# A change to a kernel

A Trainium2 kernel in raw Bass. Each change is traced through the code before it is run; then its result is given, and at the end why.

## The inputs

From the reference program:

~~~python
D_MODEL = 1024
BATCH = 1
SEQ = 1024
DEPTH = 2
CTX_LEN = 256
GRID_W = 64
NORM_EPS = 1e-6
MLSTM_WIDTH = 512
MLSTM_HEADS = 4
MLSTM_HEAD_DIM = MLSTM_WIDTH // MLSTM_HEADS
MLSTM_CHUNK = 64
RWKV_WIDTH = 512
RWKV_HEAD_DIM = 64
RWKV_HEADS = RWKV_WIDTH // RWKV_HEAD_DIM
RWKV_DECAY_LORA = 64
RWKV_ICLR_LORA = 64
RWKV_LN_EPS = 64e-5
HGRN_WIDTH = 512
HGRN_HEADS = 4
HGRN_CHUNK = 32
HYENA_WIDTH = 512
HYENA_BANDS = 16
HYENA_POS_DIM = 1 + 2 * HYENA_BANDS
HYENA_FILTER_HIDDEN = 64
HYENA_SIN_FREQ = 1.0
HYENA_FAST_DECAY = 0.3
HYENA_SLOW_DECAY = 1.5
HYENA_TARGET = 1e-2
HYENA_MOD_SHIFT = 0.05
EVEN_SPLITS = (MLSTM_WIDTH,) * 5 + (4 * MLSTM_HEADS,) + (RWKV_WIDTH,) * 4 + (2 * RWKV_DECAY_LORA, 2 * RWKV_ICLR_LORA)
EVEN_IN = sum(EVEN_SPLITS)
ODD_SPLITS = (HGRN_WIDTH,) * 5 + (HYENA_WIDTH,) * 4
ODD_IN = sum(ODD_SPLITS)
MIX_WIDTH_EVEN = MLSTM_WIDTH + RWKV_WIDTH
MIX_WIDTH_ODD = HGRN_WIDTH + HYENA_WIDTH
kernel_name = 'hybrid_mlstm_rwkv7_hgrn2_hyena_dit'
~~~

The reference program's inputs, by name, type and shape:

~~~text
x: float32 [1, 1024, 1024]
c: float32 [1, 1024]
ctx: float32 [1, 256, 1024]
c_ctx: float32 [1024]
l0_norm_g: float32 [1024]
l0_mod_w: float32 [1024, 3072]
l0_mod_b: float32 [3072]
l0_w_in: float32 [1024, 4880]
l0_w_out: float32 [1024, 1024]
l0_mlstm_conv_w: float32 [3, 1024]
l0_mlstm_gate_b: float32 [16]
l0_mlstm_norm_g: float32 [512]
l0_rwkv_mu: float32 [3, 512]
l0_rwkv_w0: float32 [2, 512]
l0_rwkv_w_up: float32 [2, 64, 512]
l0_rwkv_a0: float32 [2, 512]
l0_rwkv_a_up: float32 [2, 64, 512]
l0_rwkv_k_k: float32 [512]
l0_rwkv_k_a: float32 [512]
l0_rwkv_r_k: float32 [8, 64]
l0_rwkv_ln_w: float32 [512]
l0_rwkv_ln_b: float32 [512]
hgrn_lower_bounds: float32 [2, 512]
l1_norm_g: float32 [1024]
l1_mod_w: float32 [1024, 3072]
l1_mod_b: float32 [3072]
l1_w_in: float32 [1024, 4608]
l1_w_out: float32 [1024, 1024]
l1_hgrn_norm_g: float32 [512]
l1_hyena_short_w: float32 [3, 1536]
l1_hyena_short_b: float32 [1536]
l1_hyena_w1: float32 [33, 64]
l1_hyena_b1: float32 [64]
l1_hyena_w2: float32 [64, 64]
l1_hyena_b2: float32 [64]
l1_hyena_w3: float32 [64, 1024]
l1_hyena_bias: float32 [512]
final_norm_g: float32 [1024]
~~~

## The kernel

This version passes the check below. Parts that the changes do not touch are left out, as marked.

~~~python
from contextlib import ExitStack
import numpy as np
import concourse.bass as bass
from concourse import mybir
F32 = mybir.dt.float32
U32 = mybir.dt.uint32
ALU = mybir.AluOpType
ACT = mybir.ActivationFunctionType
AX = mybir.AxisListType
P = 128
D = 1024
KT = D // P
CTX, LAT = 256, 1024
TOK = CTX + LAT
TILES = TOK // P
CTX_TILES = CTX // P
W = 512
WT = W // P
GRID_W = 64
GRID_H = LAT // GRID_W
EPS = 1e-6
GROUPS = ((0, 256), (256, 512), (768, 512))
BANK = 512
M_HEADS, M_CHUNK = 4, 128
R_HEADS, R_DIM, R_CHUNK = 8, 64, 64
R_LN_EPS = 64e-5
GATE_ROWS = 36
def columns(spec):
    at, where = 0, {}
# ... lines 30 to 56 left out
            r = d * M_HEADS + h
            a[32 * d + h, 2 * P + r * P:2 * P + (r + 1) * P] = 1
    return a
class Program:
    SEMAPHORES_KEPT_FREE = 40
    def __init__(self, nc, ctx, dram):
        self.nc, self.ctx, self.dram = nc, ctx, dram
        scratch = lambda name, shape: nc.dram_tensor(f"scratch_{name}", shape, F32).ap()
        self.scratch = {"mix": scratch("mix", [KT, P, TOK]), "spill": scratch("spill", [4, WT, P, TOK]),
# ... lines 66 to 72 stand in the diff
        self.psum = ctx.enter_context(nc.psum_tensor("psum", [P, 8, BANK], F32))
        self.consts = self.keep("consts", [P, N_CONSTS])
        self.params = self.keep("params", [P, N_PARAMS])
        self.silu = self.keep("silu", [P, KT, 2])
    def keep(self, name, shape, dtype=F32):
        return self.ctx.enter_context(self.nc.sbuf_tensor(name, shape, dtype))
    def begin_stage(self):
        self.stages += 1
        if self.free < self.SEMAPHORES_KEPT_FREE:
# ... lines 82 to 89 left out
    def semaphores(self, name, n):
        return [self.semaphore(f"{name}{i}") for i in range(n)]
    def const(self, name, rows=P):
        at, width = CONSTS[name]
        return self.consts[0:rows, at:at + width]
    def param(self, name, i, rows=P):
        at = PARAMS[name][0] + i
        return self.params[0:rows, at:at + 1]
# ... lines 98 to 106 left out
def stage_modulated_norm(p, x, hT, ahead):
    nc = p.nc
    SLOTS, GROUPS_OF_ROWS, LATE_TILES = 4, 4, 3
    MOD, TURNED = 0, 6
    p.begin_stage()
    weight_loaded = p.semaphores("mod_weight_loaded", SLOTS)
# ... lines 113 to 120 left out
    x_loaded = p.semaphores("norm_x_loaded", SLOTS)
# ... lines 122 to 126 left out
    turned = p.semaphore("norm_turned")
# ... lines 128 to 135 left out
    with ExitStack() as local:
        sb = lambda name, shape: local.enter_context(nc.sbuf_tensor(name, shape, F32))
        weight = sb("mod_weight", [P, SLOTS, 2 * D])
        silu = p.silu
        bias, rows = sb("mod_bias", [P, BANK]), sb("mod_rows", [P, BANK])
# ... lines 141 to 144 left out
        with nc.Block() as block:
            @block.sync
            def _(sp):
                def load_x(i):
                    if i >= SLOTS:
                        sp.wait_ge(turned, i - SLOTS + 1)
                    sp.dma_start(xt[:, i % SLOTS, :], x(i)).then_inc(x_loaded[i % SLOTS], 16)
                def load_weight(k):
                    if k >= SLOTS:
                        sp.wait_ge(products_ready, k - SLOTS + 1)
                    sp.dma_start(weight[:, k % SLOTS, :], mod_w[:, k, 0:2 * D]).then_inc(weight_loaded[k % SLOTS], 16)
# ... lines 156 to 165 left out
                sp.dma_start(ahead, p.dram["l0_w_in"].rearrange("(k p) n -> p k n", p=P)[:, :, 0:W]).then_inc(ahead_loaded, 16)
                sp.wait_ge(ahead_loaded, 16)
            @block.tensor
            def _(pe):
                def shift_and_scale(k):
                    pe.wait_ge(weight_loaded[k % SLOTS], 16 * (k // SLOTS + 1))
                    for g in range(GROUPS_OF_ROWS):
                        last = nc.tensor.matmul(p.psum[group_rows(g), MOD, :], silu[:, k, :], weight[:, k % SLOTS, g * BANK:(g + 1) * BANK],
                                                start=(k == 0), stop=(k == KT - 1))
                    last.then_inc(products_ready, 1)
                def turn(i):
# ... lines 177 to 182 left out
                    last.then_inc(turned, 1)
# ... lines 184 to 214 left out
            def _(dve):
# ... lines 216 to 224 left out
                def copy(i):
                    dve.wait_ge(turned, i + 1)
# ... lines 227 to 235 left out
                nc.vector.memset(rows[:, :], 0.0).then_inc(cleared, 1)
# ... lines 237 to 249 left out
                cols = p.psum[:, MOD + 1, :].rearrange("p (c m) -> p c m", m=P)
# ... lines 251 to 269 left out
def stage_project(p, name, hT, w_dram, jobs, finish={}, silu={}, store={}, loads=(), save=None, lower={}, ahead=None, gate=None):
    nc = p.nc
    SLOTS = 2
    BANKS = 7 if gate else 8
# ... lines 274 to 278 left out
    gate_weight_loaded = p.semaphores("project_gate_weight_loaded", GATE_SLOTS)
# ... lines 280 to 285 left out
    stored = p.semaphores("project_stored", WT)
    side_loaded = p.semaphore("project_side_loaded")
    saved = p.semaphore("project_saved")
    weight_loaded = p.semaphores("project_weight_loaded", SLOTS)
    products_ready = p.semaphore("project_products_ready")
    copied = p.semaphore("project_copied")
    w_view = w_dram.rearrange("(k p) n -> p k n", p=P)
# ... lines 293 to 312 left out
    with ExitStack() as local:
        weight = local.enter_context(nc.sbuf_tensor(f"project_weight_{name}", [P, SLOTS, KT, W], F32))
        with nc.Block() as block:
            @block.sync
            def _(sp):
                for b, (col, width, *_) in enumerate(jobs):
# ... lines 319 to 325 left out
                    sp.dma_start(weight[:, slot, :, 0:width], src).then_inc(weight_loaded[slot], 16)
            @block.tensor
            def _(pe):
# ... lines 329 to 336 left out
                for b, job in enumerate(jobs):
                    slot = (b - early) % SLOTS
                    if b >= early:
                        pe.wait_ge(weight_loaded[slot], 16 * ((b - early) // SLOTS + 1))
                    for rows, n, operands, _ in units(job):
                        if u >= BANKS:
                            pe.wait_ge(copied, u - BANKS + 1)
# ... lines 344 to 394 left out
                                nc.vector.tensor_tensor(gate["rows"][group_rows(g), :], p.psum[group_rows(g), BANKS, :],
                                                        gate["bias"][group_rows(g), :], ALU.add).then_inc(gate_rows, 1)
            @block.gpsimd
            def _(pool):
                if gate:
# ... lines 400 to 403 left out
                    for k in range(KT):
                        if k >= GATE_SLOTS:
                            pool.wait_ge(gate_products, k - GATE_SLOTS + 1)
                        nc.gpsimd.dma_start(gate["weight"][:, k % GATE_SLOTS, :], mod_w[:, k, 2 * D:3 * D]).then_inc(gate_weight_loaded[k % GATE_SLOTS], 16)
                    for g in range(GATE_GROUPS):
                        pool.wait_ge(gate_rows, g + 1)
                        nc.gpsimd.dma_start(gate["dram"][:, g * BANK:(g + 1) * BANK], gate["rows"][group_rows(g), :]).then_inc(gate_stored, 16)
# ... lines 411 to 431 left out
def conv3(nc, then, dst, src, taps):
    before, here, after = taps
    then(nc.vector.tensor_scalar(dst, src, here, None, ALU.mult))
    for a, n in ((0, CTX), (CTX, LAT)):
# ... lines 436 to 447 left out
        last = p.nc.tensor.transpose(p.psum[:, bank, h * P:(h + 1) * P], y[:, t, h * P:(h + 1) * P], p.const("ident"))
# ... lines 449 to 458 left out
def stage_turn_back(p, y, tiles, scale, shift, factor, mix, first, offset=0, turn=turned_tile):
    nc = p.nc
    p.begin_stage()
    turned = p.semaphore("back_turned")
# ... lines 463 to 465 left out
    with ExitStack() as local:
        mixT = local.enter_context(nc.sbuf_tensor(f"back_mixT{first}_{len(tiles)}", [P, WT, TOK], F32))
        with nc.Block() as block:
            @block.tensor
            def _(pe):
                for i, t in enumerate(tiles):
                    if i >= 8:
                        pe.wait_ge(copied, WT * (i - 7))
                    turn(p, y, t, i % 8).then_inc(turned, 1)
            @block.scalar
            def _(act):
                for i, t in enumerate(tiles):
                    act.wait_ge(turned, i + 1)
# ... lines 479 to 483 left out
            def _(pool):
                if factor is not None:
                    for i, t in enumerate(tiles):
# ... lines 487 to 497 left out
R_CHUNKS = TOK // R_CHUNK
# ... lines 499 to 501 left out
M_IN = 5 * W + 4 * M_HEADS
R_MASKS = (4 + 1 + R_LEVELS + 1) * R_CHUNK
def const_rwkv():
    C = R_CHUNK
    s, t = np.arange(C)[:, None], np.arange(C)[None]
    out = []
    for d in range(2):
        before = (s < t) if d == 0 else (s > t)
        upto = (s <= t) if d == 0 else (s >= t)
        cols = [before, upto, upto, before, before.T]
        for n in range(R_LEVELS):
            added = before & ((s >> (n + 1)) == (t >> (n + 1))) & ((s >> n) != (t >> n))
            cols += [added]
        cols += [s == t]
        rows = np.tile(np.concatenate(cols, axis=1), (2, 1))
        pairs_of_tokens = before & ((s >> 1) == (t >> 1))
        for q in range(2):
            rows[q * C:(q + 1) * C, 3 * C * q:3 * C * q + C] = pairs_of_tokens
        out.append(rows)
# ... lines 521 to 530 left out
    made = p.semaphore("taps_made")
    at = PARAMS["r_mu"][0]
    with nc.Block() as block:
        @block.vector
        def _(dve):
            mu = p.params[:, at:at + 12]
            nc.vector.tensor_scalar(taps[:, 0, :], mu, 0.5, None, ALU.mult).then_inc(made, 1)
            nc.vector.tensor_scalar(taps[:, 1, :], mu, -1.0, 1.0, ALU.mult, ALU.add).then_inc(made, 1)
            mix_at = PARAMS["r_k_a"][0]
            nc.vector.tensor_scalar(mix_k[:, :], p.params[:, mix_at:mix_at + WT], -1.0, 1.0, ALU.mult, ALU.add).then_inc(made, 1)
# ... lines 541 to 555 stand in the diff
             for d, c in enumerate(pair)]
    N = len(steps)
# ... lines 558 to 564 stand in the diff
    col = lambda n, c, d: cols[:, n, c, 32 * d:32 * d + H]
    CONVERTED, GATED = 3 * WT, 4 * WT
    pieces = [M_IN + j * P for j in range(GATED)] + [M_IN + 4 * W, M_IN + 4 * W + P]
    units = [(q, g) for q in range(len(pieces)) for g in range(len(GROUPS))]
    passes = {256: 4, 512: 8}
    ends = np.cumsum([passes[GROUPS[g][1]] for _, g in units]).tolist()
    BEATS = GATE_BEATS + STEP_BEATS * N
    due = [4 * (m + 1) if m < GATE_BEATS else
           4 * GATE_BEATS + (ends[-1] - 4 * GATE_BEATS) * (m + 1 - GATE_BEATS) // (STEP_BEATS * N) for m in range(BEATS)]
    ends_in = [min(m for m in range(BEATS) if due[m] >= end) for end in ends]
    with ExitStack() as local:
        sb = lambda name, shape: local.enter_context(nc.sbuf_tensor("m_" + name, shape, F32))
        weight = sb("fill_weight", [P, PIECES, KT, P])
        raw, shifted = sb("fill_raw", [P, 2, TOK]), sb("fill_shifted", [P, TOK])
        carry, small = sb("carry", [R, TILES]), sb("small", [R, 3, TILES])
        junk = sb("junk", [P, P])
        rows_of = lambda a, n: a[0:R, n * TOK:(n + 1) * TOK]
# ... lines 582 to 588 left out
            a = work[:, place[0] - size:place[0]]
            if len(shape) == 2:
                return a.rearrange("p (h n) -> p h n", n=shape[1])
            return a.rearrange("p (b h n) -> p b h n", b=shape[0], n=shape[2])
        state, decayed, num = (part_of_work(2, H, P + 1) for _ in range(3))
        capped, weights, keys = (part_of_work(2, H, C) for _ in range(3))
        den = part_of_work(2, 3, H)
        chunked = lambda a: a.rearrange("r (c t) -> r c t", t=M_CHUNK)
        with nc.Block() as block:
# ... lines 598 to 607 stand in the diff
                def fill():
                    for f, (q, g) in enumerate(units):
                        at, width = GROUPS[g]
                        if g == 0:
                            pe.wait_ge(weight_loaded[q % PIECES], 16 * (q // PIECES + 1))
                        if f >= BANKS:
                            pe.wait_ge(sig["fill_copied"], f - BANKS + 1)
                        for k in range(KT):
                            last = nc.tensor.matmul(p.psum[:, FILL + f % BANKS, 0:width], weight[:, q % PIECES, k, :], hT[:, k, at:at + width],
# ... lines 617 to 622 left out
                def fill_to(beat):
                    while done[0] < due[beat]:
                        next(filling)
                        done[0] += 1
                def turn_gates():
                    pe.wait_ge(sig["exps_ready"], 4)
                    for n, row in enumerate((key_log, query_scale, peak, key_scale)):
                        for c in range(TILES):
                            last = nc.tensor.transpose(p.psum[:, n, c * R:(c + 1) * R], row[:, c * P:(c + 1) * P],
                                                       p.const("ident")[0:R, 0:R])
                        last.then_inc(sig["turned"], 1)
                    for r in range(2 * H):
# ... lines 635 to 651 stand in the diff
                        pe.wait_ge(sig["state_ready"], i)
                    for h in range(H):
                        last = nc.tensor.transpose(turned_bank[:, h * P:(h + 1) * P], kT[:, h, c * C:(c + 1) * C], p.const("ident"))
                    last.then_inc(sig["keys_turned"], 1)
                def scores(i):
                    d, c = steps[i]
                    tokens = slice(c * C, (c + 1) * C)
                    if i:
                        pe.wait_ge(sig["weighted"], i)
                    for h in range(H):
                        last = nc.tensor.matmul(p.psum[:, SCORES, h * C:(h + 1) * C], kT[:, h, tokens], qT[:, h, tokens],
                                                start=True, stop=True)
                    last.then_inc(sig["scores_ready"], 1)
                def across(i):
                    d, c = steps[i]
# ... lines 667 to 669 left out
                    for h in range(H):
                        last = nc.tensor.matmul(head_of(SHARED, h), qT[:, h, c * C:(c + 1) * C], state[:, d, h, :], start=True, stop=True)
                    last.then_inc(sig["across_ready"], 1)
                def inside(i):
                    d, c = steps[i]
                    pe.wait_ge(sig["weighted"], i + 1)
                    if i:
                        pe.wait_ge(sig["summed"], i)
                    for h in range(H):
                        last = nc.tensor.matmul(head_of(INSIDE, h), weights[:, i % 2, h, :], v_aug[:, c, h, :], start=True, stop=True)
                    last.then_inc(sig["inside_ready"], 1)
                def update(i):
                    d, c = steps[i]
                    pe.wait_ge(sig["scaled"], i + 1)
                    for h in range(H):
# ... lines 685 to 694 stand in the diff
                    turn_keys(i)
# ... lines 696 to 703 stand in the diff
                    inside(i)
                    fill_to(beat + 4)
                    update(i)
                    fill_to(beat + 5)
                    beat += STEP_BEATS
            @block.scalar
            def _(act):
                copied = [0]
                def copy_fill(f):
                    q, g = units[f]
                    at, width = GROUPS[g]
# ... lines 715 to 721 left out
                    nc.scalar.activation(dst, p.psum[:, FILL + f % BANKS, 0:width],
                                         ACT.Tanh if q == GATED else ACT.Copy).then_inc(sig["fill_copied"], 1)
                    if g == len(GROUPS) - 1 and CONVERTED <= q < GATED:
                        act.wait_ge(sig["fill_copied"], f + 1)
                        nc.scalar.activation(raw[:, q % 2, :], raw[:, q % 2, :], ACT.Silu).then_inc(sig["opened"], 1)
                def copy_fills(beat):
                    while copied[0] < len(units) and ends_in[copied[0]] < beat:
                        copy_fill(copied[0])
                        copied[0] += 1
                def take_weights(i):
                    act.wait_ge(sig["capped"], H * (i + 1))
                    if i >= 2:
                        act.wait_ge(sig["inside_ready"], i - 1)
                    nc.scalar.activation(weights[:, i % 2], capped[:, i % 2], ACT.Exp).then_inc(sig["weights_exp"], 1)
                def scale_keys(i):
                    d, c = steps[i]
# ... lines 738 to 740 left out
                    for h in range(H):
                        nc.scalar.activation(keys[:, i % 2, h, :], turned_bank[:, h * P:(h + 1) * P], ACT.Copy,
                                             scale=cols[:, 3, c, 32 * d + h:32 * d + h + 1]).then_inc(sig["keys_ready"], 1)
                def decay_state(i):
                    d, c = steps[i]
# ... lines 746 to 756 left out
                        if squares_before(i) + h:
                            act.wait_ge(sig["squared"], squares_before(i) + h)
                        nc.scalar.activation(junk[:, :], y[:, c, h * P:(h + 1) * P], ACT.Square,
                                             accum_out=sums[:, c, h:h + 1]).then_inc(sig["squared"], 1)
                act.wait_ge(sig["biased"], 1)
                nc.scalar.activation(soft_t, gate_f, ACT.Abs).then_inc(sig["soft"], 1)
                act.wait_ge(sig["soft"], 1)
                nc.scalar.activation(soft_t, soft_t, ACT.Exp, scale=-1.0).then_inc(sig["soft"], 1)
                act.wait_ge(sig["soft"], 2)
# ... lines 766 to 772 stand in the diff
                beat = GATE_BEATS
                take_weights(0)
                for i in range(N):
                    copy_fills(beat)
                    copy_fills(beat + 1)
                    scale_keys(i)
                    copy_fills(beat + 2)
                    decay_state(i)
                    copy_fills(beat + 3)
                    if i + 1 < N:
# ... lines 783 to 787 left out
                    beat += STEP_BEATS
                copy_fills(beat)
                square(N - 1)
# ... lines 791 to 803 left out
            def _(dve):
# ... lines 805 to 813 left out
                def shift(q):
                    side, here = taps[:, 0, q:q + 1], taps[:, 1, q:q + 1]
                    dve.wait_ge(sig["fill_copied"], len(GROUPS) * (q + 1))
                    if q:
                        dve.wait_ge(sig["stored"], 16 * q)
                    conv3(nc, then_shift, shifted[:, :], raw[:, q % 2, :], [side, here, side]).then_inc(sig["converted"], 1)
                shifted_to = [0]
                def shift_ended(beat):
                    q = shifted_to[0]
                    if q < CONVERTED and ends_in[len(GROUPS) * (q + 1) - 1] < beat - 1:
                        shift(q)
# ... lines 825 to 836 stand in the diff
                    dve.wait_ge(sig["scores_ready"], i + 1)
                    dve.wait_ge(sig["weights_exp"], i + 1)
                    nc.vector.tensor_tensor(weights[:, b], weights[:, b], p.psum[:, SCORES, :].rearrange("p (h n) -> p h n", h=H),
                                            ALU.mult).then_inc(sig["weighted"], 1)
                def finish(i):
                    d, c = steps[i]
                    b = i % 2
                    four = num[:, b].rearrange("p (b h) n -> p b h n", b=2)
                    dve.wait_ge(sig["across_ready"], i + 1)
                    nc.vector.tensor_tensor(
                        four, two(SHARED), col(1, c, d).rearrange("p (b h) -> p b h", b=2).unsqueeze(3).broadcast_to([P, 2, 2, P + 1]),
                        ALU.mult).then_inc(sig["scaled"], 1)
                    dve.wait_ge(sig["scaled"], i + 1)
                    dve.wait_ge(sig["inside_ready"], i + 1)
                    nc.vector.tensor_tensor(four, four, two(INSIDE), ALU.add).then_inc(sig["summed"], 1)
                    dve.wait_ge(sig["summed"], i + 1)
# ... lines 853 to 856 left out
                    inv = den[:, b, 2, :].unsqueeze(2).broadcast_to([P, H, P])
# ... lines 858 to 863 left out
                def update_state(i):
                    d, c = steps[i]
                    dve.wait_ge(sig["update_ready"], i + 1)
                    dve.wait_ge(sig["state_decayed"], H * (i + 1))
                    nc.vector.tensor_tensor(
                        state[:, d].rearrange("p (b h) n -> p b h n", b=2),
                        decayed[:, d].rearrange("p (b h) n -> p b h n", b=2), two(SHARED), ALU.add).then_inc(sig["state_ready"], 1)
                fwd, bwd = slice(0, 32), slice(32, R)
# ... lines 872 to 874 left out
                then(nc.vector.tensor_scalar(gate_i, gate_i, p.param("gate_b_i", 0, R), None, ALU.add))
                nc.vector.tensor_scalar(gate_f, gate_f, p.param("gate_b_f", 0, R), None, ALU.add).then_inc(sig["biased"], 1)
                dve.wait_ge(sig["biased"], 1)
                dve.wait_ge(sig["soft"], 1)
                then(nc.vector.tensor_scalar(gate_f, gate_f, 0.0, None, ALU.min))
                dve.wait_ge(sig["soft"], 3)
# ... lines 881 to 900 left out
                wide = lambda a: a.unsqueeze(2).broadcast_to([R, TILES, M_CHUNK])
                then(nc.vector.tensor_tensor(query_log[:, :], decay, peak, ALU.subtract))
                then(nc.vector.tensor_tensor(key_log, gate_i, decay, ALU.subtract))
                then(nc.vector.tensor_tensor(chunked(query_scale), chunked(query_log[:, :]), wide(before), ALU.add))
                then(nc.vector.tensor_tensor(whole, whole, at_end, ALU.subtract))
                then(nc.vector.tensor_tensor(chunked(key_scale), chunked(key_log), wide(whole), ALU.add))
                nc.vector.tensor_tensor(carry[:, :], whole, before, ALU.add).then_inc(sig["logs_ready"], 1)
                shift(1)
                shifted_to[0] = 2
                for n in range(4):
                    dve.wait_ge(sig["turned"], n + 1)
                    nc.vector.tensor_copy(cols[:, n], p.psum[:, n, 0:TILES * R].rearrange("p (c r) -> p c r", r=R)).then_inc(sig["columns_copied"], 1)
                dve.wait_ge(sig["turned"], 5)
                nc.vector.tensor_copy(carry_wide[:, :, :], p.psum[:, 4, 0:8 * TILES].rearrange("p (r c) -> p r c", c=TILES)).then_inc(sig["columns_copied"], 1)
                dve.wait_ge(sig["columns_copied"], 5)
                nc.vector.memset(state, 0.0).then_inc(cleared, 1)
                cap_logs(0)
                beat = GATE_BEATS
                for i in range(N):
# ... lines 920 to 923 left out
                    if i + 1 < N:
                        cap_logs(i + 1)
                    finish(i)
                    beat += STEP_BEATS
                update_state(N - 1)
                while shifted_to[0] < CONVERTED:
                    shift_ended(BEATS + 2)
def mlstm_branch(p, free, hT, y, sums, taps, down, spill, gate_dram, ahead):
    nc = p.nc
    w_in = p.dram["l0_w_in"]
    with ExitStack() as local:
# ... lines 935 to 937 left out
        query_log = sb("m_query_log", [GATE_ROWS, TOK])
        masks = sb("m_masks", [P, 2 * P + 8 * P])
        cols = sb("m_cols", [P, 4, TILES, GATE_ROWS])
# ... lines 941 to 943 left out
        gate_i, gate_f = (work[0:GATE_ROWS, n * TOK:(n + 1) * TOK] for n in range(2))
        conv = lambda out, which: (lambda then, j: conv3(
            nc, then, out[:, j, :], raw[:, j, :], [p.param("conv_w", 8 * tap + WT * which + j) for tap in range(3)]))
        stage_project(p, "m", hT, w_in, [
            (0, W, ACT.Copy, raw, False, GROUPS), (W, W, ACT.Copy, raw, False, GROUPS),
# ... lines 949 to 959 left out
def stage_gate_and_prepare(p, hT, free, w_in, y, sums, mix, spill, bonus_dram, operands, down, up, mix_k, chunk_decay):
    nc = p.nc
    ITEMS, SLOTS, UNITS = 2 * R_PAIRS, 5, 2 * TILES
    END = ITEMS * SLOTS
    LAST = END + 6
    PROJECT, TURN, RING, SMALL = 0, 2, 3, 7
# ... lines 966 to 971 left out
    sig = {n: p.semaphore("gp_" + n) for n in names}
    chain = p.semaphore("dve_chain")
    o_loaded = p.semaphores("gp_o_loaded", 4)
    kr_loaded = p.semaphores("gp_kr_loaded", 2)
    queries_stored, keys_stored = p.semaphore("gp_queries_stored"), p.semaphore("gp_keys_stored")
    mix_stored = p.semaphores("gp_mix_stored", 2)
# ... lines 978 to 997 left out
    with ExitStack() as local:
        sb = lambda name, shape: local.enter_context(nc.sbuf_tensor(f"gp_{name}", shape, F32))
        weight = sb("weight", [P, 2, KT, W])
# ... lines 1001 to 1006 left out
        norms, inverse_rows, spread = sb("norms", [P, 3, 2 * TILES]), sb("inverse_rows", [2 * TILES, P]), sb("spread", [2 * TILES, TOK])
# ... lines 1008 to 1011 left out
        with nc.Block() as block:
            @block.sync
            def _(sp):
                w_view = w_in.rearrange("(k p) n -> p k n", p=P)
# ... lines 1016 to 1018 left out
                for i in range(4):
                    ks = slice(2 * i, 2 * i + 2)
                    sp.dma_start(weight[:, 0, ks, :], w_view[:, ks, 3 * W:4 * W]).then_inc(o_loaded[i], 16)
                sp.dma_start(r_in[:, :], spill[1, 0]).then_inc(sig["r_loaded"], 16)
                sp.dma_start(spread[:, :], p.dram["const_spread"]).then_inc(sig["spread_loaded"], 16)
                sp.dma_start(weight[:, 1, :, :], w_view[:, :, 4 * W:5 * W]).then_inc(sig["z_loaded"], 16)
# ... lines 1025 to 1035 left out
            def _(pe):
# ... lines 1037 to 1076 left out
                def spread_inverse(j):
                    if j == 0:
                        pe.wait_ge(sig["spread_loaded"], 16)
# ... lines 1080 to 1091 left out
                def turn(t):
# ... lines 1093 to 1097 left out
                    last.then_inc(sig["turned"], 1)
# ... lines 1099 to 1123 left out
            def _(act):
# ... lines 1125 to 1157 left out
                def take_exps(n):
                    act.wait_ge(sig["logs_summed"], n + 1)
                    nc.scalar.activation(log_w[:, :], log_w[:, :], ACT.Exp, scale=half_e).then_inc(sig["exps_ready"], 1)
                    nc.scalar.activation(grown[:, :], decay[:, :], ACT.Exp, scale=half_e).then_inc(sig["exps_ready"], 1)
                    act.wait_ge(sig["exps_ready"], 3 * n + 2)
                    nc.scalar.activation(decay[:, :], decay[:, :], ACT.Exp, scale=-half_e).then_inc(sig["exps_ready"], 1)
                def scale_turned(t):
                    act.wait_ge(sig["turned"], t + 1)
# ... lines 1166 to 1232 left out
            def _(dve):
# ... lines 1234 to 1265 left out
                def normalize_keys(j):
                    dve.wait_ge(sig["raw_keys_ready"], j + 1)
                    for g in range(len(GROUPS)):
                        dve.wait_ge(sig["ring_ready"], place["spread", j, g] + 1)
                        a = group(kk[:, j % 2, :], g)
                        nc.vector.tensor_tensor(a, a, ring_bank("spread", j, g), ALU.mult).then_inc(sig["spread_read"], 1)
                    dve.wait_ge(sig["spread_read"], ring[place["spread", j, 2]][4])
# ... lines 1273 to 1278 left out
                for s in range(LAST):
# ... lines 1280 to 1293 left out
                    if item and i == 2:
# ... lines 1295 to 1298 left out
                        dve.wait_ge(sig["exps_ready"], 3 * n + 3)
# ... lines 1300 to 1321 left out
def stage_rwkv_scan(p, arena, operands, v_dram, vT, chunk_decay, y, next_weights):
    nc = p.nc
    C, J = R_CHUNK, R_PAIRS
    HALF = J * C
    TOP = R_LEVELS - 1
    steps = [(d, c) for d in range(2) for c in scan_order(d, R_CHUNKS, CTX // R_CHUNK)]
    N = len(steps)
# ... lines 1329 to 1334 left out
    operands_loaded = p.semaphores("r_operands_loaded", SLOTS)
# ... lines 1336 to 1364 left out
    both = [(j, q) for j in range(J) for q in range(2)]
    with ExitStack() as local:
# ... lines 1367 to 1384 left out
        PAIR, KEYS, TURN, STRICT, CHAIN, OUT = 0, (2, 5), 3, 5, 6, 7
        bank = lambda b: p.psum[:, b, :]
        narrow = lambda a: a.rearrange("p (j n) -> p j n", n=C)
        paired = lambda a: a.rearrange("p (j n) -> p j n", n=P)
        at = lambda lane, j: slice((lane * J + j) * C, (lane * J + j + 1) * C)
# ... lines 1390 to 1396 left out
        with nc.Block() as block:
# ... lines 1398 to 1413 left out
            def _(pe):
# ... lines 1415 to 1435 left out
                def turn_keys(b):
                    for lane in range(2):
# ... lines 1438 to 1440 left out
                        if lane == 1:
                            pe.wait_ge(strict_read, min(2 * (b + 2), N))
# ... lines 1443 to 1446 left out
                def turn_v(b, lane):
# ... lines 1448 to 1451 left out
                    pe.wait_ge(products_read, min(4 * (b + 1) + 2 * lane, 2 * N))
# ... lines 1453 to 1566 left out
            def _(act):
# ... lines 1568 to 1590 left out
                def copy_y(b, lane):
                    if direction(b) == 0:
                        act.wait_ge(outputs_ready, 2 * b + lane + 1)
                        nc.scalar.copy(y[:, steps[2 * b + lane][1]], narrow(bank(OUT)[:, 0:HALF])).then_inc(y_copied, 1)
# ... lines 1595 to 1630 left out
            def _(dve):
# ... lines 1632 to 1671 left out
                def update_state(b, lane):
# ... lines 1673 to 1678 left out
                    nc.vector.tensor_tensor(
                        state[:, :, :], state[:, :, :], chunk_decay[:, d, :, c].unsqueeze(2).broadcast_to([P, J, C]), ALU.mult).then_inc(state_ready, 1)
# ... lines 1681 to 1726 left out
def stage_finish(p, y_chunks, bonus_dram, factor_dram, mix, weights, late, gate_dram, x, x_out, stored, next_gate_dram, hT):
    nc = p.nc
    H, SLOTS = R_HEADS, 3
    OUT, BONUS, BACK, NORM, MOD = 0, 4, 5, 6, 7
# ... lines 1731 to 1737 left out
    sig = {n: p.semaphore("fin_" + n) for n in names}
    chain = p.semaphore("dve_chain")
    rows_loaded = p.semaphores("fin_rows_loaded", KT)
    bonus_loaded, factor_loaded, mix_loaded, x_loaded = (p.semaphores(f"fin_{n}_loaded", SLOTS) for n in ("bonus", "factor", "mix", "x"))
    gate_weight_loaded = p.semaphores("fin_gate_weight_loaded", GATE_SLOTS)
# ... lines 1743 to 1750 left out
    with ExitStack() as local:
        sb = lambda name, shape: local.enter_context(nc.sbuf_tensor("fin_" + name, shape, F32))
        weight = sb("weight", [P, KT, D])
# ... lines 1754 to 1758 left out
        bias, rows = sb("bias", [P, 2, BANK]), sb("rows", [P, BANK])
# ... lines 1760 to 1775 left out
        with nc.Block() as block:
            @block.sync
            def _(sp):
# ... lines 1779 to 1786 left out
                def load_weight(k):
                    sp.dma_start(weight[:, k, :], p.dram["l0_w_out"][k * P:(k + 1) * P, :]).then_inc(rows_loaded[k], 16)
# ... lines 1789 to 1807 left out
                for t in range(SLOTS, TILES):
# ... lines 1809 to 1814 left out
                    sp.wait_ge(sig["summed"], t - SLOTS + 1)
# ... lines 1816 to 1908 left out
            def _(act):
# ... lines 1910 to 1933 left out
                def square_rows(t):
                    act.wait_ge(sig["summed"], t + 1)
# ... lines 1936 to 1953 left out
            def _(pool):
# ... lines 1955 to 1963 left out
                def store(t):
                    pool.wait_ge(sig["summed"], t + 1)
# ... lines 1966 to 1977 left out
                for g in range(GATE_GROUPS):
                    pool.wait_ge(sig["gate_rows"], g + 1)
                    nc.gpsimd.dma_start(next_gate_dram[:, g * BANK:(g + 1) * BANK], rows[group_rows(g), :]).then_inc(sig["gate_stored"], 16)
# ... lines 1981 to 1984 left out
            def _(dve):
# ... lines 1986 to 2008 left out
                def finish_rows(t):
# ... lines 2010 to 2017 left out
                    nc.vector.tensor_tensor(out, out, xt[:, t % SLOTS, :], ALU.add).then_inc(sig["summed"], 1)
# ... lines 2019 to 2040 left out
                cols = p.psum[:, MOD, :].rearrange("p (c m) -> p c m", m=P)
                for g in range(2):
                    k4 = slice(WT * g, WT * (g + 1))
                    nc.vector.tensor_copy(shift[:, k4, :], cols[:, :, group_rows(g)]).then_inc(sig["scale_ready"], 1)
# ... lines 2045 to 2090 left out
def stage_output(p, layer, arena, mix, gate_dram, x, tiles, x_out, stored, final_gain=None):
    nc = p.nc
    p.begin_stage()
    rows_loaded = p.semaphores("out_rows_loaded", KT)
    loaded = p.semaphore("out_loaded")
    x_loaded = p.semaphores("out_x_loaded", 2)
    products_ready = p.semaphore("out_products_ready")
    gated = p.semaphore("out_gated")
    summed = p.semaphore("out_summed")
# ... lines 2100 to 2104 left out
    at = tiles[0] * P
    with ExitStack() as local:
        sb = lambda name, shape: local.enter_context(nc.sbuf_tensor(f"out_{name}{layer}", shape, F32))
        weight = sb("weight", [P, KT, D])
# ... lines 2109 to 2116 left out
        with nc.Block() as block:
            @block.sync
            def _(sp):
                for k in range(KT):
                    sp.dma_start(mixT[:, k, at:TOK], mix[k, :, at:TOK]).then_inc(rows_loaded[k], 16)
                    sp.dma_start(weight[:, k, :], p.dram[f"l{layer}_w_out"][k * P:(k + 1) * P, :]).then_inc(rows_loaded[k], 16)
# ... lines 2123 to 2156 left out
            def _(act):
                if final_gain is not None:
                    for i in range(len(tiles)):
                        act.wait_ge(summed, i + 1)
# ... lines 2161 to 2167 left out
            def _(dve):
# ... lines 2169 to 2174 left out
                for i, t in enumerate(tiles):
# ... lines 2176 to 2184 left out
                    nc.vector.tensor_tensor(out, out, xt[:, i % 2, :], ALU.add).then_inc(summed, 1)
# ... lines 2186 to 2197 left out
        before = (s < t) if d == 0 else (s > t)
# ... lines 2199 to 2202 left out
def stage_hgrn(p, arena, hT, w_dram, mix):
    nc = p.nc
    H, C, L = G_HEADS, G_CHUNK, G_LEVELS
    SLOTS, RING, BANKS, PIECES = TILES, 3, 3, 5
# ... lines 2207 to 2212 left out
    sig = {n: p.semaphore("g_" + n) for n in names}
# ... lines 2214 to 2219 left out
    weight_loaded = p.semaphores("g_weight_loaded", PIECES)
    pieces = (("gate0", 2 * W), ("q", 0), ("gate1", 3 * W), ("v", W), ("z", 4 * W))
# ... lines 2222 to 2228 left out
        before = total
# ... lines 2230 to 2251 left out
    ends_in = lambda f: min(s for s in due if due[s] >= fills[f][3])
# ... lines 2253 to 2255 left out
    SCORES, KEYS, OUT, FILL = 0, 3, 4, 5
    free = arena[:, KT * TOK:]
    level = lambda w, n: free[:, ((L * w + n) % RING) * LAT:][:, 0:LAT]
    at = RING * LAT
# ... lines 2260 to 2273 left out
    with ExitStack() as local:
        sb = lambda name, shape: local.enter_context(nc.sbuf_tensor(f"g_{name}", shape, F32))
        weight = sb("weight", [P, PIECES, KT, P])
# ... lines 2277 to 2291 left out
        with nc.Block() as block:
            @block.sync
            def _(sp):
                w_view = w_dram.rearrange("(k p) n -> p k n", p=P)
                for n, (name, head) in enumerate(in_order):
# ... lines 2297 to 2301 left out
                    sp.dma_start(weight[:, slot_of[name]], w_view[:, :, col:col + P]).then_inc(weight_loaded[slot_of[name]], 16)
# ... lines 2303 to 2309 left out
            def _(pe):
                done = [0]
                def fill():
                    for f, (name, head, part, _) in enumerate(fills):
                        if f >= BANKS:
                            pe.wait_ge(sig["fill_copied"], f - BANKS + 1)
# ... lines 2316 to 2324 left out
                        if f == first_of[name, head]:
                            pe.wait_ge(weight_loaded[slot_of[name]], 16 * (head + 1))
# ... lines 2327 to 2349 left out
                def scores(w, n, g):
                    h, d = units[w]
                    m = group(w, n, g)
                    if g == 0 and n < L:
                        pe.wait_ge(sig["scaled"], (L + 2) * w + n + 1)
# ... lines 2355 to 2367 left out
                    last.then_inc(sig["scores_ready"], 1)
                fill_to(due[LEAD])
                for s in range(LAST):
# ... lines 2371 to 2374 left out
                    if scan:
                        h, d = units[u]
                        c = scan_order(d, TILES, CTX_TILES)[i]
                        if i == 0:
                            pe.wait_ge(sig["scaled"], (L + 2) * (u + 1))
# ... lines 2380 to 2564 left out
                        nc.vector.tensor_tensor(queried, queried, query, ALU.mult).then_inc(sig["scaled"], 1)
                    elif i == L:
                        nc.vector.tensor_tensor(k_decayed(w), k_decayed(w), k[:, w % 2, :], ALU.mult).then_inc(sig["scaled"], 1)
                    else:
                        nc.vector.tensor_tensor(q_decayed(w), q_decayed(w), q[:, h % 2, :], ALU.mult).then_inc(sig["scaled"], 1)
# ... lines 2570 to 2689 left out
        before, here, after = (p.param("short_w", 3 * WT * tap + n) for tap in range(3))
# ... lines 2691 to 2693 left out
        last = nc.vector.scalar_tensor_tensor(o[:, 0:LAT - 1], r[:, 1:LAT], after, o[:, 0:LAT - 1], ALU.mult, ALU.add)
# ... lines 2695 to 2699 left out
def stage_hyena_inputs(p, hT, w_in, raw, uT, x0T, x1T, token_sums, hidden, w3, sums, differences, magnitudes):
# ... lines 2701 to 2707 left out
    PAIRS, UNITS, PRODUCTS, EVICTIONS, BANKS, FILTER = 2 * WT, 4, 7, 7, 6, 6
# ... lines 2709 to 2715 left out
    w_view = w_in.rearrange("(k p) n -> p k n", p=P)
    p.begin_stage()
    first_loaded = p.semaphores("y_first_loaded", 2)
    weight_loaded = p.semaphores("y_weight_loaded", 2)
# ... lines 2720 to 2736 left out
    summed = p.semaphore("f_summed")
# ... lines 2738 to 2742 left out
    bank = lambda made: p.psum[:, made % BANKS, :]
    tokens = lambda half, g: hT[:, HALF * half:HALF * (half + 1), CTX + g * BANK:CTX + (g + 1) * BANK]
    with ExitStack() as local:
        sb = lambda name, shape: local.enter_context(nc.sbuf_tensor(f"yf_{name}", shape, F32))
        weight = sb("weight", [P, 2, KT, 2 * P])
# ... lines 2748 to 2981 left out
def stage_turn_u(p, uT, u_tok, x0T, zT):
    nc = p.nc
    p.begin_stage()
    turned = p.semaphore("turn_turned")
# ... lines 2986 to 3003 left out
def stage_transforms(p, u_tok, sums, differences, magnitudes, uT, x0T, coefficients, work, spectra, mix):
# ... lines 3005 to 3018 left out
    biased = p.semaphore("t_biased")
# ... lines 3020 to 3180 left out
def grid_columns(a):
    columns_per_tile = P // GRID_H
    def rows(t):
# ... lines 3184 to 3202 left out
def host_arrays(inputs):
# ... lines 3204 to 3207 left out
    def rows(v, n=P):
# ... lines 3209 to 3260 left out
~~~

## The check

Each version is built for the chip and then run in the instruction-level simulator with its race detector on. The run must end, and the outputs must be finite and agree with the reference within bounds. A version can fail by a data race, a semaphore race, a deadlock, NaN or inf, wrong values, a read of memory that it has not written, or a refusal by the build. The simulator fills memory that was never written with NaN and refuses most reads of bytes that still belong to an earlier tile. The race detector takes semaphore waits and drains, with what follows from them, as order. Queue order serves between TensorE's matmuls and transposes, except in the row-tile case below; on another engine it does not order a compute instruction's write after an earlier compute instruction's read, whatever the distance. It also counts as data races, when nothing orders them, two engines on one PSUM bank and 32-partition quadrant, reads included; two matmuls from different row tiles of one tiling mode into one bank and quadrant; and two Pool instructions in which different Q7 cores both read or both write the same 16 partitions, the cores being counted from each operand's start partition. A wait on an engine's compute instruction covers its earlier compute instructions. Most reads of SBUF or PSUM bytes last written under another tensor's name are refused, padding included.

## Change 1, to the kernel above

~~~diff
--- before.py
+++ after.py
@@ -66,7 +66,7 @@
                         "bonus": scratch("bonus", [WT, P, TOK]),
                         "operands": scratch("operands", [2, R_CHUNKS, P, 2, R_PAIRS, 2, R_CHUNK]),
                         "gate": scratch("gate", [2, P, 2, D]), "x1": scratch("x1", [TOK, D]),
-                        "z": scratch("z", [P, LAT // P, W])}
+                        "z": scratch("z", [P, LAT // P, W]), "query_log": scratch("query_log", [GATE_ROWS, TOK])}
         self.stages, self.in_use, self.free = 0, [], 144
         self.x1_stored = [nc.alloc_semaphore(name=f"x1_stored{i}") for i in range(2)]
         self.out_stored = [nc.alloc_semaphore(name=f"out_stored{i}") for i in range(2)]
@@ -541,15 +541,16 @@
 def stage_mlstm(p, hT, w_in, qT, kT, v_aug, work, query_log, masks, cols, carry_wide, y, sums, taps, down, spill):
     nc = p.nc
     H, C, R = M_HEADS, M_CHUNK, GATE_ROWS
-    BANKS, PIECES, GATE_BEATS, STEP_BEATS = 2, 4, 14, 6
+    BANKS, PIECES, GATE_BEATS, STEP_BEATS = 2, 4, 18, 6
     p.begin_stage()
-    names = ("biased", "soft", "logs_ready", "exps_ready", "turned", "columns_copied",
-             "spread_ready", "scores_ready", "capped", "weights_exp", "weighted", "inside_ready", "across_ready", "scaled", "summed",
+    names = ("biased", "soft", "logs_ready", "exps_ready", "turned", "columns_copied", "logs_stored",
+             "scores_ready", "capped", "weights_exp", "weighted", "inside_ready", "across_ready", "scaled", "summed",
              "keys_turned", "keys_ready", "update_ready", "state_decayed", "state_ready", "y_ready", "squared",
              "fill_ready", "fill_copied", "converted", "opened", "stored")
     sig = {n: p.semaphore("m_" + n) for n in names}
     chain, shift_chain = p.semaphore("dve_chain"), p.semaphore("m_shift_chain")
     cleared = p.semaphore("m_cleared")
+    spread_loaded = p.semaphores("m_spread_loaded", 2)
     weight_loaded = p.semaphores("m_weight_loaded", PIECES)
     z_stored = p.semaphores("m_z_stored", 2)
     steps = [(d, c) for pair in zip(scan_order(0, TILES, CTX_TILES), scan_order(1, TILES, CTX_TILES))
@@ -558,7 +559,9 @@
     second = {i: c for i, (d, c) in enumerate(steps) if any(cc == c for _, cc in steps[:i])}
     squares_before = lambda i: H * sum(1 for other in second if other < i)
     caps, sel = masks[:, 0:2 * P], masks[:, 2 * P:]
-    LOGS, SCORES, INSIDE, SHARED, FILL = 0, 1, (2, 4), (4, 6), 6
+    stored_logs = p.scratch["query_log"]
+    spread = lambda i: sel[:, (i % 2) * H * C:(i % 2 + 1) * H * C].rearrange("p (h n) -> p h n", h=H)
+    SCORES, INSIDE, SHARED, FILL = 1, (2, 4), (4, 6), 6
     two = lambda banks: p.psum[:, banks[0]:banks[1], 0:2 * (P + 1)].rearrange("p b (h n) -> p b h n", h=2)
     head_of = lambda banks, h: p.psum[:, banks[0] + h // 2, (h % 2) * (P + 1):(h % 2 + 1) * (P + 1)]
     turned_bank = p.psum[:, SHARED[0], :]
@@ -598,10 +601,33 @@
             @block.sync
             def _(sp):
                 w_view = w_in.rearrange("(k p) n -> p k n", p=P)
-                for q, at in enumerate(pieces):
+                def load_piece(q):
                     if q >= PIECES:
                         sp.wait_ge(sig["fill_ready"], len(GROUPS) * (q - PIECES + 1))
-                    sp.dma_start(weight[:, q % PIECES], w_view[:, :, at:at + P]).then_inc(weight_loaded[q % PIECES], 16)
+                    sp.dma_start(weight[:, q % PIECES], w_view[:, :, pieces[q]:pieces[q] + P]).then_inc(weight_loaded[q % PIECES], 16)
+                def load_spread(i):
+                    d, c = steps[i]
+                    if i >= 2:
+                        sp.wait_ge(sig["capped"], H * (i - 1))
+                    rows = stored_logs[32 * d:32 * d + H, c * C:(c + 1) * C]
+                    sp.dma_start(spread(i), rows.unsqueeze(0).broadcast_to([P, H, C])).then_inc(spread_loaded[i % 2], 16)
+                piece_due = [0 if q < PIECES else ends_in[len(GROUPS) * (q - PIECES + 1) - 1] for q in range(len(pieces))]
+                spread_due = [GATE_BEATS + STEP_BEATS * (i - 3) + 4 for i in range(N)]
+                q = 0
+                while q < len(pieces) and piece_due[q] < GATE_BEATS - 9:
+                    load_piece(q)
+                    q += 1
+                sp.wait_ge(sig["logs_ready"], 1)
+                sp.dma_start(stored_logs, query_log[:, :]).then_inc(sig["logs_stored"], 16)
+                sp.wait_ge(sig["logs_stored"], 16)
+                sp.wait_ge(sig["turned"], 5)
+                for i in range(N):
+                    while i >= 2 and q < len(pieces) and piece_due[q] <= spread_due[i]:
+                        load_piece(q)
+                        q += 1
+                    load_spread(i)
+                for last in range(q, len(pieces)):
+                    load_piece(last)
             @block.tensor
             def _(pe):
                 done = [0]
@@ -635,17 +661,6 @@
                         last = nc.tensor.matmul(p.psum[:, 4, r * TILES:(r + 1) * TILES], sel[0:R, r * P:(r + 1) * P], carry[:, :],
                                                 start=True, stop=True)
                     last.then_inc(sig["turned"], 1)
-                def spread_logs(i):
-                    d, c = steps[i]
-                    if i:
-                        pe.wait_ge(sig["capped"], H * i)
-                    else:
-                        pe.wait_ge(sig["columns_copied"], 5)
-                    for h in range(H):
-                        r = d * H + h
-                        last = nc.tensor.matmul(p.psum[:, LOGS, h * C:(h + 1) * C], sel[0:R, r * P:(r + 1) * P],
-                                                query_log[:, c * C:(c + 1) * C], start=True, stop=True)
-                    last.then_inc(sig["spread_ready"], 1)
                 def turn_keys(i):
                     d, c = steps[i]
                     if i:
@@ -685,10 +700,8 @@
                         last = nc.tensor.matmul(head_of(SHARED, h), keys[:, i % 2, h, :], v_aug[:, c, h, :], start=True, stop=True)
                     last.then_inc(sig["update_ready"], 1)
                 for m in range(GATE_BEATS):
-                    if m == GATE_BEATS - 4:
+                    if m == GATE_BEATS - 8:
                         turn_gates()
-                    if m == GATE_BEATS - 1:
-                        spread_logs(0)
                     fill_to(m)
                 beat = GATE_BEATS
                 for i in range(N):
@@ -696,8 +709,6 @@
                     fill_to(beat)
                     scores(i)
                     fill_to(beat + 1)
-                    if i + 1 < N:
-                        spread_logs(i + 1)
                     fill_to(beat + 2)
                     across(i)
                     fill_to(beat + 3)
@@ -766,7 +777,7 @@
                 nc.scalar.activation(soft_t, soft_t, ACT.Ln, bias=1.0).then_inc(sig["soft"], 1)
                 for m in range(GATE_BEATS):
                     copy_fills(m)
-                    if m == GATE_BEATS - 6:
+                    if m == GATE_BEATS - 10:
                         act.wait_ge(sig["logs_ready"], 1)
                         for row, sign in ((query_scale, 1.0), (peak, -1.0), (key_scale, 1.0), (carry[:, :], 1.0)):
                             nc.scalar.activation(row, row, ACT.Exp, scale=sign).then_inc(sig["exps_ready"], 1)
@@ -825,12 +836,12 @@
                         shifted_to[0] += 1
                 def cap_logs(i):
                     d, c = steps[i]
-                    dve.wait_ge(sig["spread_ready"], i + 1)
+                    dve.wait_ge(spread_loaded[i % 2], 16 * (i // 2 + 1))
                     if i >= 2:
                         dve.wait_ge(sig["weights_exp"], i - 1)
                     for h in range(H):
                         nc.vector.scalar_tensor_tensor(
-                            capped[:, i % 2, h, :], p.psum[:, LOGS, h * C:(h + 1) * C], cols[:, 0, c, 32 * d + h:32 * d + h + 1],
+                            capped[:, i % 2, h, :], spread(i)[:, h, :], cols[:, 0, c, 32 * d + h:32 * d + h + 1],
                             caps[:, d * P:(d + 1) * P], ALU.add, ALU.min).then_inc(sig["capped"], 1)
                 def weigh(i):
                     b = i % 2
~~~

### Trace

1. Hunks in order.
 - Scratch: new DRAM tensor `query_log`, [36, 1280].
 - Constants: `GATE_BEATS` goes 14 to 18. `spread_ready` is dropped, `logs_stored` and two `m_spread_loaded` are added.
 - Views: `LOGS` (bank 0) is gone, and `spread(i)` is a 512-column half of `sel`, that is of `masks[:, 256:1280]`.
 - sync: `load_piece`, `load_spread`, one store of `query_log`, and a merged issue order.
 - tensor: `spread_logs` is removed with its waits on `capped` and on `columns_copied`. `turn_gates` stays at m = 10.
 - scalar: the exps stay at m = 8.
 - vector: `cap_logs` reads `spread(i)` in SBUF and waits for `spread_loaded`.

2. Semaphores. Old count: 27 names, two chains, `cleared`, 4 weight, 2 z, total 36. New: 38. `begin_stage` compares against 40 kept free. Its body is left out, but 38 is under 40, so this stage fits. Effects on later stages lie in unseen lines.

3. Store of the logs. Is `query_log` complete when the DMA reads it? It is written by `then(nc.vector.tensor_tensor(query_log[:, :], decay, peak, ...))`, and `logs_ready` is raised by the later `carry` instruction on the same engine. A wait covers earlier ones. Then `sp.wait_ge(sig["logs_stored"], 16)` precedes every broadcast read, which is what the Trainium skill's DMA page asks: wait for the full completion increment. All 36 rows are written, and the rows read are 0..3 and 32..35. Written before read, ordered.

4. Overwriting `sel`. Its readers are the eight matmuls of `turn_gates`, whose last one raises `turned` to 5 (four increments for the rows, one after the r loop). `sp.wait_ge(sig["turned"], 5)` stands before `load_spread(0)`. Matmuls complete in program order, so all eight reads are over. `caps` is columns 0..255 and is not touched.

5. Spread slots. i = 0 and 1 have no extra wait and fill different halves. i = 2 waits `capped` >= 4, which is all heads of `cap_logs(0)`. i = 10 waits 36, which ends `cap_logs(8)`. i = 19 waits 72, ending `cap_logs(17)`. The consumer waits 16*(i//2+1) on its own parity: 16, 16, 32, ..., 160 for i = 19. One semaphore per slot, and the next increment on a slot is issued only after its reader. Shapes: source [4,128] broadcast to [128,4,128], destination [128,4,128] with unit inner step, partitions in dim 0. The vector operands are all in SBUF from partition 0, fp32, legal. Clean.

6. Can the merged sync order block? Each piece is 20 passes, total 360, and `due[m]` = 4(m+1) below 18, then 72 + 2.4(m-17) floored. `piece_due`: q=4 at 4, q=5 at 9, q=6 at 14, q=7 at 21, q=8 at 29, ..., q=17 at 104. Before the logs: `< 9` admits q = 0..4. Piece 4 waits `fill_ready` >= 3, met when PE ends beat 4, which needs only pieces and ACT copies. At i = 2 `spread_due` is 16, so q = 5 and 6 load. Piece 6 waits `fill_ready` 9, reached at beat 14, before any scan step. At i = 3, 22 admits q = 7, waiting on beat 21, inside PE step 0. That step needs only spreads 0 and 1. In general 6i+4 lies in PE step i-3, while spread i serves `cap_logs(i)` in DVE step i-1. No cycle.

7. Gate work. ACT at m = 8 has copied units whose end beat is below 8: units 0..4. PE runs to `fill_to(9)`, done = 40, the end of unit 5, which needs `fill_copied` >= 4. Met. Then `turn_gates` waits `exps_ready` 4, which follows `logs_ready`. DVE's `shift(1)` needs `fill_copied` 6. Unit 5 is copied by ACT at m = 10, and ACT does not wait for PE's turn there beyond unit 5, already filled. No deadlock.

8. Waits that went with the removed block. `spread_logs(0)` held `pe.wait_ge(sig["columns_copied"], 5)` before the scan. What did it protect? `turn_gates` writes banks 0..3 (transposes) and bank 4 (carry). DVE reads them by `nc.vector.tensor_copy(cols[:, n], p.psum[:, n, ...])` and `tensor_copy(carry_wide..., p.psum[:, 4, 0:8 * TILES]...)`, the fifth `columns_copied`. The next PE writes into banks 4 and 1 are:
 - `turn_keys(0)` into `turned_bank`, bank `SHARED[0]` = 4, columns 0..511;
 - `scores(0)` into bank 1.
 Their own waits are `if i: pe.wait_ge(sig["state_ready"], i)` and `if i: pe.wait_ge(sig["weighted"], i)`. At i = 0 neither waits.

9. Does something else order DVE's bank-4 read before `turn_keys(0)`? In PE, after `turn_gates` come `fill_to(10)` to `fill_to(17)`, done = 72, exactly the end of unit 10. Its waits are `weight_loaded` for pieces 2 and 3, which sync loads without any wait, and `fill_copied` at most 10 - 2 + 1 = 9. Unit 8's end beat is 14, so ACT copies it at m = 15, ahead of `take_weights(0)`, the first ACT line that depends on `capped` and so on the column copies. Could the left-out lines 715 to 721 of `copy_fill` carry a wait on `converted` for reuse of `raw`? For units 6..8 (q = 2) slot reuse would concern `shift(0)`. Even `shift(1)` is issued before the column copies on DVE. A wait on an engine covers earlier instructions only, so neither would cover the copies.

10. Any PE line left out that might wait? The diff's old lines 635..651 and 685..694 join the printed 652 and 695 without gap: main loop `turn_keys(i)` is the first call at i = 0. The remaining reader of `columns_copied`, on DVE, does not hold PE. So PE's transposes into bank 4 and DVE's `carry_wide` copy, same quadrants and overlapping columns 0..79, are unordered. `scores(0)` in bank 1 against the `cols[:, 1]` copy is the same fault.

11. Timing: beats 10..17 give 32 passes of slack, which may let the copies win in practice and keep values right. Between engines the detector counts only waits and drains and what follows from them, and slack is neither. The Trainium skill's PSUM page makes any TensorE write beside a VectorE read of one bank and quadrant a collision unless guarded by semaphore.

12. Weighing. The DRAM round trip, the slots and the sync order close. The dropped `columns_copied` wait leaves an unguarded write after read in banks 4 and 1 at i = 0, on every schedule. The forecast is a data race, met first at `turn_keys(0)` against the `carry_wide` copy.

Verdict before the run: it fails with a data race (chance of passing: 6 in 100).

### Result

The version failed with a data race.

~~~text
PsumBankConflict: PSUM bank conflict (core 0): PE WRITE(psum) and the earlier DVE READ(psum) both use PSUM bank 4, partitions 0-31, and nothing orders them: the earlier instruction is DVE instruction #163 and engine PE is only synchronized with DVE instructions through #153.
Prior Instruction I-2863 : DVE TensorCopy wait:S[m_turned_5]>=5 out=[dt.float32@m_carry_wide_set:[[80, 128], [1, 80]]] in=[dt.float32@psum_set+2048:[[4096, 128], [1, 80]]]  update:S[m_columns_copied_5]++1
Current Instruction I-1313 :  PE Matmult out=[dt.float32@psum_set+2048:[[4096, 128], [1, 128]]] in=[dt.float32@consts_set:[[640, 128], [1, 128]], dt.float32@arena_set+15360:[[20480, 128], [1, 128]]] start_tensor_calc=True stop_tensor_calc=True is_transpose=True tile_size=(128, 128) tile_position=(0, 0) 
~~~

## Trying a fix

Steps 8 to 10 found this fault: PE's `turn_keys(0)` transpose into bank 4 meets DVE #163, the `carry_wide` copy that raises `columns_copied`. PE is synchronized only through #153. One wait ahead of the scan also covers `scores(0)` in bank 1.

~~~diff
--- before.py
+++ after.py
@@ -704,4 +704,5 @@
                         turn_gates()
                     fill_to(m)
+                pe.wait_ge(sig["columns_copied"], 5)
                 beat = GATE_BEATS
                 for i in range(N):
~~~

The wait covers all five column copies before the first scan writes to banks 4 and 1. No cycle arises: the copies need `turned` 5, already issued, and fills through unit 5. The removed `capped` wait also covered the state memset; `across(0)` is likely still held through `keys_ready`, raised after ACT waits `capped`, but its waits are left out. That and an unseen second fault are the main risks, which leaves passing likely. Chance of passing: 86 in 100.

The patched version passed the check.

The run confirms that the one wait orders all the column copies before the scan's first writes to banks 4 and 1, and that no second fault shows in the simulator; it was not run on a chip. The patch cures the fault. It keeps the DRAM round trip and gives up only the freedom of PE to start the scan before the copies end. That `across(0)` is held through `keys_ready` remains a guess at left-out lines.

## Why change 1 failed

Before the change, the wait inside `spread_logs(0)`, ahead of the scan, protected banks 1 and 4 along with the bank 0 that it wrote. The rule is in the Trainium skill's PSUM page and the stated check: a TensorE access and a VectorE access to one bank and quadrant must be ordered, and queue position on either engine does not do it. In the check a semaphore wait does, also when the order follows through another engine. A chip would be exposed too, to `PSUM_COLLISION` or a `carry_wide` read after overwriting. The 32 fill passes between make an actual overlap less likely (not run).

The trace in hindsight. Steps 8 to 10 decided it: they asked what the removed wait protected and found nothing in its place at i = 0. The result settles the doubt in step 9 about left-out lines 715 to 721 of `copy_fill`: nothing in them carried PE's view of DVE as far as the copy. Step 2 left `begin_stage` open; the run of the patched version ended and passed with it.

The semaphore total of 38, the `piece_due` values and the `capped` waits of steps 2, 5 and 6 hold when recounted. The second place named, `scores(0)` in bank 1 against the `cols[:, 1]` copy, was equally unordered. In the patched version it comes after the same wait on PE.

To carry over. When a change removes a block from an engine's stream, list each wait in it and look for later instructions that relied on it, on that engine or on one that waits on that engine, above all first-trip PSUM writes whose own wait is guarded by `if i:`.
